# A change to a kernel

A Trainium2 kernel in Tile. Each change is traced through the code before it is run; then its result is given, and at the end why.

## The inputs

From the reference program:

~~~python
D_MODEL = 1024
BATCH = 1
SEQ = 256
DEPTH = 1
D_MIX = D_MODEL
HEAD_DIM = 64
NSA_HEADS = 8
NSA_KV_HEADS = 2
NSA_WIDTH = NSA_HEADS * HEAD_DIM
KV_W = NSA_KV_HEADS * HEAD_DIM
CONV_GROUPS = 8
CONV_WIDTH = D_MIX - NSA_WIDTH
CONV_K = 3
CMP_BLK = 32
CMP_STRIDE = 16
SEL_BLK = 64
SEL_TOPN = 8
WINDOW = 512
Q_BLK = 64
FORCE_SCORE = 1e4
REL_BUCKETS = 32
REL_MAX_DIST = 128
PEER_HEADS = 8
PEER_NKEYS = 128
PEER_EXPERTS = PEER_NKEYS * PEER_NKEYS
PEER_QDIM = 128
PEER_TOPK = 16
PEER_CHUNK = 128
EPS = 1e-6
IN_SIZES = (NSA_WIDTH, KV_W, KV_W, KV_W, KV_W, KV_W, KV_W, NSA_HEADS * 3,
            CONV_WIDTH, CONV_WIDTH, CONV_WIDTH)
IN_COLS = sum(IN_SIZES)
SPLIT_POINTS = tuple(int(v) for v in np.cumsum(IN_SIZES)[:-1])
ATT_HEADS = 8
ATT_HEAD_DIM = 128
ATT_WIDTH = ATT_HEADS * ATT_HEAD_DIM
MOBA_BLOCK = 256
MOBA_TOPK = 3
Q_CHUNK = 128
ROPE_THETA = 500000.0
ROPE_DIM = ATT_HEAD_DIM // 4
GDN_HEADS = 8
GDN_KDIM = 128
GDN_VDIM = 128
GDN_KWIDTH = GDN_HEADS * GDN_KDIM
def setup_inputs(seed=0):
    out = dict(first_inputs(seed))
    for name, value in second_inputs(seed + 1).items():
        if name != "x":
            out[name + "_2"] = value
    return out
def setup_inputs(seed=0):
    import zlib
    import numpy as np
    out = dict(_drawn_inputs(seed))
    spreads = {}
    factors = {'ln_ffn_g': 2.837, 'cmp_pe_k': 8.0, 'norm_attn_g': 3.153, 'norm_conv_g': 3.226}
    for name, (base, spread) in spreads.items():
        noise = np.random.default_rng([zlib.crc32(name.encode()), seed]).standard_normal(out[name].shape)
        drawn = base * np.exp(spread * noise) if base else spread * noise
        out[name] = __import__('jax').numpy.asarray(drawn.astype(out[name].dtype))
    for name, factor in factors.items():
        out[name] = (out[name] * factor).astype(out[name].dtype)
    return out
~~~

## The kernel

This version passes the check below. Parts that the changes do not touch are left out, as marked.

~~~python
import numpy as np
from contextlib import ExitStack
import concourse.bass as bass
import concourse.tile as tile
from concourse import mybir
from concourse._compat import with_exitstack
F32 = mybir.dt.float32
F32R = mybir.dt.float32r
F16 = mybir.dt.float16
I32 = mybir.dt.int32
U32 = mybir.dt.uint32
AF = mybir.ActivationFunctionType
ALU = mybir.AluOpType
AX = mybir.AxisListType
PSUM = bass.MemoryType.PSUM
EPS = 1e-6
NEG = -1e30
class Loads:
    def __init__(self, eng, pool, order, ahead, tag):
        self.eng, self.pool, self.order, self.n, self.tag = eng, pool, order, ahead, tag
        self.loaded = self.used = 0
        self.cap = len(order)
        self.t = {}
    def fill(self):
        while self.loaded < min(self.used + self.n, self.cap):
            t = self.pool.tile([128, 1024], F32, tag=self.tag, name=self.tag)
            self.eng.dma_start(t, self.order[self.loaded])
            self.t[self.loaded] = t
            self.loaded += 1
    def next(self):
        self.fill()
        t = self.t.pop(self.used)
        self.used += 1
        return t
class Splits:
    def __init__(self, nc, loads, pool, ahead):
        self.nc, self.loads, self.pool, self.n = nc, loads, pool, ahead
        self.eng = nc.vector
        self.cut = self.used = 0
        self.hl = {}
        self.part = None
        self.alt = {}
    def upper(self, n=3):
        if self.part is None and self.cut < min(self.used + n, len(self.loads.order)):
            t = self.loads.next()
            h, l = self.alt[self.cut]() if self.cut in self.alt else [self.pool.tile([128, 1024], F32R, tag=n, name=n) for n in ("wh", "wl")]
            self.nc.scalar.copy(h, t)
            self.part = t, h, l
    def fill(self, n=None):
        n = self.n if n is None else n
        while self.cut < min(self.used + n, len(self.loads.order)):
            self.upper(n)
            t, h, l = self.part
            self.eng.tensor_tensor(l, t, h.bitcast(F32), op=ALU.subtract)
            self.hl[self.cut] = (h, l)
            self.cut += 1
            self.part = None
            self.loads.fill()
    def take(self, n):
        self.fill(n)
        r = [self.hl.pop(self.used + i) for i in range(n)]
        self.used += n
        return r
    def next(self):
        self.fill(1)
        r = self.hl.pop(self.used)
        self.used += 1
        self.fill()
        return r
class Robin:
    def __init__(self, width):
        self.active, self.queue, self.width = [], [], width
    def add(self, gen):
        self.queue.append(gen)
    def step(self):
        if self.queue and len(self.active) < self.width:
            self.active.append(self.queue.pop(0))
        for g in list(self.active):
            try:
                next(g)
            except StopIteration:
                self.active.remove(g)
        return bool(self.active or self.queue)
    def drain(self):
        while self.step():
            pass
def split3(nc, out, pairs, mid=None):
    n = len(pairs)
    for i, ((wh, wl), (xh, xl)) in enumerate(pairs):
        if mid is not None:
            mid(i)
        nc.tensor.matmul(out, lhsT=wh, rhs=xh, start=(i == 0), stop=False)
        nc.tensor.matmul(out, lhsT=wh, rhs=xl, start=False, stop=False)
        nc.tensor.matmul(out, lhsT=wl, rhs=xh, start=False, stop=(i == n - 1))
@with_exitstack
def tile_block(ctx, tc, a, VEC, out):
    nc = tc.nc
    V, S, P, T = nc.vector, nc.scalar, nc.gpsimd, nc.tensor
    ctx.enter_context(tc.manual_schedule())
    const = ctx.enter_context(tc.tile_pool(reuse_waits="tile", name="const", bufs=1))
    raw = ctx.enter_context(tc.tile_pool(reuse_waits="tile", name="raw", bufs=4))
    spl = ctx.enter_context(tc.tile_pool(reuse_waits="tile", name="spl", bufs=3))
    act = ctx.enter_context(tc.tile_pool(reuse_waits="tile", name="act", bufs=1))
    mmp = ctx.enter_context(tc.tile_pool(reuse_waits="tile", name="mmp", bufs=2, space=PSUM))
    xT = act.tile([128, 8, 256], F32, name="xT")
    vec = const.tile([128, a["vec"].shape[1]], F32, name="vec")
    blobs = {"vec": vec}
    def vc(name, i=0, n=None):
        b, o, w = VEC[name]
        return blobs[b][:, o + i:o + i + (w - i if n is None else n)]
    cn = vc
    ones = const.tile([128, 128], F32, name="ones")
    epst = const.tile([128, 1], F32, name="epst")
    V.memset(ones, 1.0)
    V.memset(epst, EPS)
    hH = act.tile([128, 8, 256], F32R, name="hH")
    hL = act.tile([128, 8, 256], F32R, name="hL")
    modT = const.tile([128, 48], F32, name="modT")
# ... lines 119 to 121 left out
    nsa = ph1.enter_context(tc.tile_pool(reuse_waits="tile", name="nsa", bufs=1))
    n2 = ph1.enter_context(tc.tile_pool(reuse_waits="tile", name="n2", bufs=2))
    mp = ExitStack()
    modp = mp.enter_context(tc.tile_pool(reuse_waits="tile", name="modp", bufs=1))
    modr = mp.enter_context(tc.tile_pool(reuse_waits="tile", name="modr", bufs=8))
    crow = modp.tile([1, 1024], F32, name="crow")
# ... lines 128 to 136 left out
    cb_ = modp.tile([128, 1024], F32, name="cb_")
    def warm(ps, n):
        for _ in range(n):
            T.matmul(ps[:, 0:128], lhsT=ones, rhs=ones, start=True, stop=True)
    for i in range(2):
        ps = mmp.tile([128, 512], F32, tag="mm", name="cps_")
# ... lines 143 to 145 left out
    def col_sums(ps, sq, first, last):
        for tt in range(2):
            T.matmul(ps[:, tt:tt + 1], lhsT=sq[:, 128 * tt:128 * tt + 128], rhs=ones[:, 0:1], start=first and tt == 0, stop=last,
                     skip_group_check=True)
    def spread(out, r, dg):
        for tt in range(2):
            V.tensor_scalar(dg[:, tt], cn("ident"), r[:, tt:tt + 1], None, op0=ALU.mult)
        T.matmul(out, lhsT=ones, rhs=dg.rearrange("p t k -> p (t k)"), start=True, stop=True)
    def rstd(ps, n, out):
        r = n2.tile([128, 2], F32, tag="rcol", name="rcol")
        S.activation(r, ps, AF.Sqrt, bias=epst, scale=1.0 / n)
        V.reciprocal(r, r)
        spread(out, r, n2.tile([128, 2, 128], F32, tag="rs", name="dg", bufs=1))
    def mod_col():
        if m1.used == 48:
            return
        u = ordr[m1.used]
        t = m1.next()
        V.tensor_tensor_reduce(t, t, cb_, 1.0, 0.0, ALU.mult, ALU.add, modT[:, u:u + 1])
        m1.fill()
    kall = nsa.tile([128, 528], F32, name="kall")
    zc = nsa.tile([128, 4, 258], F32, name="zc")
    vrep = nsa.tile([16, 128], F32, name="vrep")
    for t in (kall, zc, vrep):
        V.memset(t, 0.0)
    pooled = []
    def pool_mod():
        u = ordr[m1.used]
        m1.n = 0
        t = m1.next()
        P.tensor_tensor(t, t, cb_, op=ALU.mult)
        pooled.append((t, u))
    def sum_mod():
        t, u = pooled.pop(0)
        S.activation(t, t, AF.Copy, accum_out=modT[:, u:u + 1])
        m1.n = 8 - len(pooled)
        m1.fill()
    A1 = const.tile([128, 8], F32, name="A1")
    A2 = const.tile([128, 8], F32, name="A2")
    b1p = const.tile([128, 8], F32, name="b1p")
    sq = nsa.tile([128, 8, 256], F32, tag="sq", name="sq")
    xr = nsa.tile([128, 8, 256], F32, tag="xr", name="xr")
    nsav = nsa.tile([128, a["nsav"].shape[1]], F32, name="nsav")
    blobs["nsav"] = nsav
    cw1 = nsa.tile([128, 2, 16, 64], F32, tag="cw1", name="cw1")
    bias = nsa.tile([128, 8, 256], F32, name="bias")
    S.activation(sq, xT, AF.Square)
    V.tensor_scalar(b1p, vc("bmod", 8, 8), 1.0, None, op0=ALU.add)
    ps = mmp.tile([128, 256], F32, tag="mm", name="ss")
    warm(ps, 6)
    for k in range(8):
        col_sums(ps, sq[:, k], k == 0, k == 7)
    def spare():
        t = nsa.tile([128, 2, 1024], F32R, tag="cw1", name="wx")
        return t[:, 0], t[:, 1]
    ws.alt[2] = spare
    w1.n = 0
    ws.eng = P
    ws.fill(2)
    ws.eng = V
    ws.fill(3)
    mod_col()
    mod_col()
    pb = mmp.tile([128, 256], F32, tag="mm", name="rbc")
    rs = n2.tile([128, 256], F32, tag="aff2", name="rs", bufs=1)
    rstd(ps[:, 0:2], 1024, pb)
    S.copy(rs, pb)
    for k in range(2):
        P.tensor_tensor(xr[:, k], xT[:, k], rs, op=ALU.mult)
    for k in range(8):
        while m1.used < 2 * k + 2:
            mod_col()
        V.tensor_scalar(A1[:, k:k + 1], modT[:, 8 + k:9 + k], b1p[:, k:k + 1], vc("lnmix", k, 1), op0=ALU.add, op1=ALU.mult)
        V.tensor_tensor(modT[:, k:k + 1], modT[:, k:k + 1], vc("bmod", k, 1), op=ALU.add)
        t = n2.tile([128, 256], F32, tag="aff", name="aff")
        S.activation(t, xr[:, k], AF.Identity, bias=modT[:, k:k + 1], scale=A1[:, k:k + 1])
        S.copy(hH[:, k], t)
        (V if k == 7 else P).tensor_tensor(hL[:, k], t, hH[:, k].bitcast(F32), op=ALU.subtract)
        if k < 6:
            P.tensor_tensor(xr[:, k + 2], xT[:, k + 2], rs, op=ALU.mult)
    w1.n = 4
    w1.fill()
    hooks, marks = [], {3, 7}
    def half_way(i):
        if i in marks:
            for f in hooks:
                f()
    def unit_T(parts=None, ps=None):
        H, L = ws.next()
        ps = mmp.tile([128, 256], F32, tag="mm", name="pj") if ps is None else ps
        split3(nc, ps, [((H[:, 128 * k:128 * k + 128], L[:, 128 * k:128 * k + 128]), x) for k, x in enumerate(parts or h_parts)], half_way)
        return ps
    def units_T(outs, parts, between=None, order=None):
        hl = ws.take(len(outs))
        for k in order or range(8):
            xh, xl = parts[k]
            if between is not None:
                between(k)
            for ps, (H, L) in zip(outs, hl):
                wh, wl = H[:, 128 * k:128 * k + 128], L[:, 128 * k:128 * k + 128]
                T.matmul(ps, lhsT=wh, rhs=xh, start=(k == (order or [0])[0]), stop=False)
                T.matmul(ps, lhsT=wh, rhs=xl, start=False, stop=False)
                T.matmul(ps, lhsT=wl, rhs=xh, start=False, stop=(k == (order or [7])[-1]))
        ws.fill(1)
    h_parts = [(hH[:, k], hL[:, k]) for k in range(8)]
    kcT = nsa.tile([128, 2, 256], F32, name="kcT")
    qT = nsa.tile([128, 4, 256], F32, name="qT")
    vN = nsa.tile([128, 2, 256], F32, name="vN")
    gT = nsa.tile([24, 256], F32, name="gT")
    gN = nsa.tile([128, 2, 24], F32, name="gN")
    oc = nsa.tile([128, 4, 256], F32, name="oc")
    oa = nsa.tile([128, 4, 256], F32, name="oa")
    sqcm = nsa.tile([128, 8, 256], F32, tag="sq", name="sqcm")
    sqc, sqm = sqcm[:, 0:4], sqcm[:, 4:8]
    px = ph1.enter_context(tc.tile_pool(reuse_waits="tile", name="px", bufs=2, space=PSUM))
    def proj():
        o2 = [mmp.tile([128, 256], F32, tag="mm", name="pj") for _ in range(2)] + [px.tile([128, 256], F32, tag="o", name="pj")]
        scr = px.tile([128, 128], F32, tag="t", name="scr")
        units_T(o2, h_parts, lambda k: warm(scr, 12 if k == 0 else 5 if k > 1 else 0))
        for i in range(2):
            S.copy(kcT[:, i], o2[i])
        yield
        S.activation(gT, o2[2][0:24], AF.Tanh, scale=0.5)
        yield
        for m in range(4):
            S.activation(qT[:, m], unit_T(), AF.Copy, scale=0.125)
            if m == 2:
                for tt in range(2):
                    pt = px.tile([128, 24], F32, tag="s1", name="pg", bufs=1)
                    T.transpose(pt, gT[:, 128 * tt:128 * tt + 128], cn("ident")[0:24, 0:24])
                    V.tensor_scalar(gN[:, tt], pt, 0.5, 0.5, op0=ALU.mult, op1=ALU.add)
            yield
        for i in range(2):
            S.copy(kall[:, 256 * i:256 * i + 256], unit_T())
            yield
        ps = [px.tile([128, 256], F32, tag=t, name="pv", bufs=1) for t in ("s1", "s0")]
        for u in range(2):
            H, L = ws.next()
            for tt in range(2):
                s = slice(128 * tt, 128 * tt + 128)
                for kk in range(4):
                    k = 4 * u + kk
                    cs = slice(256 * kk, 256 * kk + 256)
                    T.matmul(ps[tt], lhsT=hH[:, k, s], rhs=H[:, cs], start=(k == 0), stop=False)
                    T.matmul(ps[tt], lhsT=hH[:, k, s], rhs=L[:, cs], start=False, stop=False)
                    T.matmul(ps[tt], lhsT=hL[:, k, s], rhs=H[:, cs], start=False, stop=(k == 7))
                half_way(3 + 4 * tt)
            if u == 1:
                for tt in range(2):
                    S.copy(vN[:, tt], ps[tt])
            yield
        for i in range(4):
            ccs = n2.tile([128, 256], F32, tag="cc", name="cc")
            S.copy(ccs, unit_T())
            yield
            V.tensor_tensor(zc[:, i, 2:258], unit_T(), ccs, op=ALU.mult)
            yield
            y = n2.tile([128, 256], F32, tag="y", name="y")
            w = lambda j: vc("convw", 3 * i + j, 1)
            V.tensor_scalar(y, zc[:, i, 2:258], w(2), None, op0=ALU.mult)
            V.scalar_tensor_tensor(y, zc[:, i, 1:257], w(1), y, ALU.mult, ALU.add)
            V.scalar_tensor_tensor(y, zc[:, i, 0:256], w(0), y, ALU.mult, ALU.add)
            V.tensor_tensor(oc[:, i], unit_T(), y, op=ALU.mult)
            yield
            S.activation(sqc[:, i], oc[:, i], AF.Square)
    kcmp = kall[:, 512:528]
    PcT = nsa.tile([128, 2, 128], F32, name="PcT")
    Vbd = nsa.tile([128, 4, 128], F32, name="Vbd")
    def compress():
        for i, (w2, pen) in enumerate((("wk2", "pek"), ("wv2", "pev"))):
            blk = n2.tile([128, 2, 16, 15], F32, tag="blk", name="blk")
            for g in range(2):
                src = kcT[64 * g:64 * g + 64, i]
                for u in range(2):
                    win = bass.AP(tensor=src.tensor, offset=src.offset + u, ap=[src.ap[0], [2, 16], [16, 15]])
                    pe = vc(pen)[64 * g:64 * g + 64, u:32:2]
                    V.tensor_tensor(blk[64 * u:64 * u + 64, g], win, pe.unsqueeze(2).to_broadcast([64, 16, 15]), op=ALU.add)
                yield
            ps = px.tile([64, 2, 16], F32, tag="t", name="cps")
            for j in range(16):
                T.matmul(ps[:, :, 0:15], lhsT=cw1[:, i, j], rhs=blk[:, :, j], start=(j == 0), stop=(j == 15))
            yield
            gl = n2.tile([128, 16], F32, tag="gl", name="gl")
            for g in range(2):
                S.activation(gl[64 * g:64 * g + 64, 0:15], ps[:, g, 0:15], AF.Gelu_apprx_tanh)
            yield
            if i == 0:
                p2 = px.tile([128, 16], F32, tag="t", name="cp2")
                T.matmul(p2[:, 0:15], lhsT=vc(w2), rhs=gl[:, 0:15], start=True, stop=True)
                yield
                V.tensor_copy(kcmp[:, 0:15], p2[:, 0:15])
            else:
                p2 = px.tile([16, 128], F32, tag="t", name="cp3")
                T.matmul(p2[0:15], lhsT=gl[:, 0:15], rhs=vc(w2), start=True, stop=True)
                yield
                V.tensor_copy(vrep[0:15], p2[0:15])
                p3 = px.tile([128, 128], F32, tag="t", name="cp4")
                T.matmul(p3, lhsT=cn("rep")[0:16], rhs=vrep, start=True, stop=True)
                yield
                V.tensor_tensor(Vbd, cn("hm").rearrange("p (m c) -> p m c", m=4), p3.unsqueeze(1).to_broadcast([128, 4, 128]), op=ALU.mult)
    def cmp_attn():
        while units[0] < 6:
            yield
        for tt in range(2):
            ps = [px.tile([128, 4, 16], F32, tag="t", name="sc") for _ in range(2)]
            for h in range(8):
                p0 = 64 * (h // 4)
                T.matmul(ps[h // 4][:, h % 4], lhsT=qT[p0:p0 + 64, h % 4, 128 * tt:128 * tt + 128], rhs=kcmp[p0:p0 + 64],
                         start=True, stop=True)
            if tt == 0:
                start_heads()
            yield
            e = n2.tile([128, 8, 16], F32, tag="ce", name="ce")
            m = n2.tile([128, 8, 1], F32, tag="cm", name="cm")
            for g in range(2):
                V.tensor_tensor(e[:, 4 * g:4 * g + 4], ps[g], vc("cbias", 128 * tt + 64 * g, 64).rearrange("p (h n) -> p h n", h=4), op=ALU.add)
            V.tensor_reduce(m, e, axis=AX.X, op=ALU.max)
            V.tensor_tensor(e, e, m.to_broadcast([128, 8, 16]), op=ALU.subtract)
            S.activation(e, e, AF.Exp)
            yield
            V.tensor_reduce(m, e, axis=AX.X, op=ALU.add)
            V.reciprocal(m, m)
            V.scalar_tensor_tensor(m, gN[:, tt].rearrange("p (h b) -> p h b", b=3)[:, :, 0:1], cn("rowm")[:, tt:tt + 1], m, ALU.mult, ALU.mult)
            V.tensor_tensor(e, e, m.to_broadcast([128, 8, 16]), op=ALU.mult)
            pt = px.tile([128, 128], F32, tag="o", name="ct")
            T.transpose(pt, e.rearrange("p h n -> p (h n)"), cn("ident"))
            yield
            S.copy(PcT[:, tt], pt)
    ops = {}
    def head(h):
        m, g = h % 4, h // 4
        p0 = 64 * g
        while units[0] < 8:
            yield
        s1 = px.tile([128, 512], F32, tag="s1", name="s1", bufs=1)
        s0 = px.tile([128, 256], F32, tag="s0", name="s0", bufs=1)
        ks = kall[p0:p0 + 64, 0:512]
        T.matmul(s1, lhsT=qT[p0:p0 + 64, m, 128:256], rhs=ks, start=True, stop=True)
        T.matmul(s0, lhsT=qT[p0:p0 + 64, m, 0:128], rhs=ks.rearrange("p (b k) -> p b k", b=2)[:, :, 0:128], start=True, stop=True)
        yield
        e1 = n2.tile([128, 2, 256], F32, tag="e1", name="e1")
        e0 = n2.tile([128, 2, 128], F32, tag="e0", name="e0")
        mx = n2.tile([128, 4], F32, tag="mx", name="mx")
        sm = n2.tile([128, 4], F32, tag="sm", name="sm")
        for b in range(2):
            V.tensor_tensor_reduce(e0[:, b], s0[:, 128 * b:128 * b + 128], bias[:, h, 128:256], 1.0, NEG, ALU.add, ALU.max, mx[:, b:b + 1])
            V.tensor_tensor_reduce(e1[:, b], s1[:, 256 * b:256 * b + 256], bias[:, h], 1.0, NEG, ALU.add, ALU.max, mx[:, 2 + b:3 + b])
        V.tensor_scalar(mx, mx, -1.0, None, op0=ALU.mult)
        marked["scores"] += 1
        yield
        for b in range(2):
            S.activation(e0[:, b], e0[:, b], AF.Exp, bias=mx[:, b:b + 1], accum_out=sm[:, b:b + 1])
            S.activation(e1[:, b], e1[:, b], AF.Exp, bias=mx[:, 2 + b:3 + b], accum_out=sm[:, 2 + b:3 + b])
        yield
        V.reciprocal(sm, sm)
        V.tensor_tensor(sm.rearrange("p (t b) -> p t b", t=2), sm.rearrange("p (t b) -> p t b", t=2), gN[:, :, 3 * h + 1:3 * h + 3], op=ALU.mult)
        for b in range(2):
            V.tensor_scalar(e0[:, b], e0[:, b], sm[:, b:b + 1], None, op0=ALU.mult)
            V.tensor_scalar(e1[:, b], e1[:, b], sm[:, 2 + b:3 + b], None, op0=ALU.mult)
        yield
        t0 = px.tile([128, 2, 256], F32, tag="t", name="t0")
        t1 = px.tile([128, 2, 128], F32, tag="t", name="t1")
        for b in range(2):
            T.transpose(t0[:, b, 0:128], e0[:, b], cn("ident"))
            T.transpose(t0[:, b, 128:256], e1[:, b, 0:128], cn("ident"))
            T.transpose(t1[:, b], e1[:, b, 128:256], cn("ident"))
        yield
        p0t = n2.tile([128, 2, 256], F32, tag="p0", name="p0t")
        p1t = n2.tile([128, 2, 128], F32, tag="p1", name="p1t")
        S.copy(p0t, t0)
        V.tensor_copy(p1t, t1)
        marked["copies"] += 1
        yield
        if g == 0:
            ops[m] = px.tile([128, 256], F32, tag="o", name="ops")
            T.matmul(ops[m], lhsT=Vbd[:, m], rhs=PcT.rearrange("p t k -> p (t k)"), start=True, stop=False, skip_group_check=True)
        o = ops[m]
        for b in range(2):
            vs = lambda kt: vN[:, kt, 128 * b + 64 * g:128 * b + 64 * g + 64]
            last = (b == 1 and g == 1)
            T.matmul(o[p0:p0 + 64], lhsT=vs(0), rhs=p0t[:, b], start=False, stop=False, skip_group_check=True)
            T.matmul(o[p0:p0 + 64, 128:256], lhsT=vs(1), rhs=p1t[:, b], start=False, stop=last, skip_group_check=True)
        yield
        if g == 1:
            S.copy(oa[:, m], ops.pop(m))
            S.activation(sqm[:, m], oa[:, m], AF.Square)
    marked = {"scores": 0, "copies": 0, "heads": 0}
    mix = {}
    def counted(g):
        yield from g
        marked["heads"] += 1
    def norm_conv():
        while marked["scores"] < 8:
            yield
        ps = px.tile([128, 256], F32, tag="s0", name="ss", bufs=1)
        for i in range(4):
            col_sums(ps, sqc[:, i], i == 0, i == 3)
        yield
        while marked["copies"] < 8:
            yield
        S.activation(dum, epst, AF.Sqrt)
        ssa[0] = px.tile([128, 256], F32, tag="o", name="ssa")
        for i in range(3):
            col_sums(ssa[0], sqm[:, i], i == 0, False)
        r = px.tile([128, 256], F32, tag="s1", name="rc", bufs=1)
        rstd(ps[:, 0:2], 512, r)
        sum_mod()
        sum_mod()
        yield
        yield from halves(oc, 4, r, [(hH[:, k], hL[:, k]) for k in range(4, 8)])
    def halves(src, k0, r, hl):
        last = None
        for k in range(5):
            if k < 4:
                t = n2.tile([128, 256], F32, tag="aff", name="aff")
                V.scalar_tensor_tensor(t, src[:, k], vc("nmix", k0 + k, 1), r, ALU.mult, ALU.mult)
                S.copy(hl[k][0], t)
            if last is not None:
                V.tensor_tensor(hl[k - 1][1], last, hl[k - 1][0].bitcast(F32), op=ALU.subtract)
            last = t
            yield
    ssa = [None]
    dum = const.tile([128, 1], F32, name="dum")
    rr = Robin(1)
    def start_heads():
        marks.clear()
        marks.update((3, 7))
        rr.width = 3
        for m in range(4):
            rr.add(counted(head(m)))
            rr.add(counted(head(m + 4)))
    def beside():
        rr.step()
        units[1] += 1
        if units[0] > 9 and m1.used < 34 and (units[1] % 2 == 0 or units[0] < 14):
            mod_col()
    units = [0, 0]
    hooks.append(beside)
    for _ in proj():
        units[0] += 1
        n = units[0]
        if n == 1:
            nc.sync.dma_start(nsav, a["nsav"])
            for i in range(2):
                nc.sync.dma_start(cw1[:, i], a["cw1"][i])
            nc.sync.dma_start(bias, a["rbias"])
        if n == 3:
            marks.clear()
            marks.update((3, 7))
            rr.add(compress())
            rr.add(cmp_attn())
        if n == 5:
            m1.cap = 48
            m1.fill()
        if n == 8:
            ws.eng = P
    rr.active.append(norm_conv())
    ws.fill(3)
    for _ in range(6):
        pool_mod()
    while marked["heads"] < 8:
        rr.step()
    rr.drain()
    hooks.clear()
    ahl = nsa.tile([128, 2, 4, 256], F32R, tag="xr", name="ahl")
    col_sums(ssa[0], sqm[:, 3], False, True)
    ra = px.tile([128, 256], F32, tag="s0", name="ra", bufs=1)
    rstd(ssa[0][:, 0:2], 512, ra)
    sum_mod()
    sum_mod()
    parts = [(ahl[:, 0, k], ahl[:, 1, k]) for k in range(4)]
    for _ in halves(oa, 0, ra, parts):
        pass
    parts += [(hH[:, k], hL[:, k]) for k in range(4, 8)]
    ws.alt[ws.used + 3] = spare
    sq2 = nsa.tile([128, 8, 256], F32, tag="sq", name="sq2")
    banks = [(mmp, "mm", None), (mmp, "mm", None), (px, "s1", 1), (px, "t", None), (px, "t", None)]
    def bank(k):
        p, tag, b = banks[k % 5]
        return p.tile([128, 256], F32, tag=tag, name="pj", **({"bufs": b} if b else {}))
    o8 = [bank(k) for k in range(3)]
    units_T(o8, parts, None, [4, 5, 6, 7, 0, 1, 2, 3])
    ss2 = px.tile([128, 256], F32, tag="o", name="ss2")
    sum_mod()
    sum_mod()
    for k in range(8):
        if 3 <= k + 2 < 8:
            o8.append(unit_T(parts, bank(k + 2)))
        V.tensor_tensor(modT[:, 16 + k:17 + k], modT[:, 16 + k:17 + k], vc("bmod", 16 + k, 1), op=ALU.add)
        V.scalar_tensor_tensor(xT[:, k], o8[k], modT[:, 16 + k:17 + k], xT[:, k], ALU.mult, ALU.add)
        S.activation(sq2[:, k], xT[:, k], AF.Square)
        if k > 1:
            col_sums(ss2, sq2[:, k - 2], k == 2, False)
        while m1.used < min(36 + 2 * k, 48):
            mod_col()
    col_sums(ss2, sq2[:, 6], False, False)
    V.tensor_tensor(modT[:, 24:48], modT[:, 24:48], vc("bmod", 24, 24), op=ALU.add)
    V.scalar_tensor_tensor(A2, modT[:, 32:40], 1.0, vc("lnffn"), ALU.add, ALU.mult)
    col_sums(ss2, sq2[:, 7], False, True)
    rs2 = px.tile([128, 256], F32, tag="s0", name="rs2", bufs=1)
    rstd(ss2[:, 0:2], 1024, rs2)
    warm(px.tile([128, 128], F32, tag="o", name="scr"), 0)
    prev = None
    for k in range(9):
        if k < 8:
            t = n2.tile([128, 256], F32, tag="aff", name="aff")
            V.scalar_tensor_tensor(t, xT[:, k], A2[:, k:k + 1], rs2, ALU.mult, ALU.mult)
            S.activation(hH[:, k], t, AF.Identity, bias=modT[:, 24 + k:25 + k])
        if prev is not None:
            V.scalar_tensor_tensor(hL[:, k - 1], prev, modT[:, 23 + k:24 + k], hH[:, k - 1].bitcast(F32), ALU.add, ALU.subtract)
        prev = t
    q2 = [mmp.tile([128, 256], F32, tag="mm", name="pj") for _ in range(2)]
    units_T(q2, h_parts)
    mp.close()
    ph1.close()
    NK = 128
    NA = 29
    HALF = 64
    GS = 1024.0
    NA_SEG = [16 // (i + 1) for i in range(8)]
    SEG = [sum(NA_SEG[:i]) for i in range(9)]
    NC = SEG[8] + 8
    pe_ = ExitStack()
    ou = ExitStack()
    pk_p = pe_.enter_context(tc.tile_pool(reuse_waits="tile", name="pk_p", bufs=1))
    actp = pe_.enter_context(tc.tile_pool(reuse_waits="tile", name="actp", bufs=NA + 1))
    dsp = ctx.enter_context(tc.tile_pool(name="dsp", bufs=1, space=bass.MemoryType.DRAM))
    dact = dsp.tile([HALF - NA, 128, 256], F32, name="dact")
    wp = pe_.enter_context(tc.tile_pool(reuse_waits="tile", name="wp", bufs=2))
    gps = pe_.enter_context(tc.tile_pool(reuse_waits="tile", name="gps", bufs=2, space=PSUM))
    G = pk_p.tile([128, HALF, 256], F32, name="G")
    iT = pk_p.tile([128, 2, 256], F16, name="iT")
    gB = pk_p.tile([128, 2, 256], F16, name="gB")
    iota2 = pk_p.tile([128, 128, 2], F16, name="iota2")
    V.tensor_copy(iota2, cn("iota").unsqueeze(2).to_broadcast([128, 128, 2]))
    ro = ExitStack()
    rp1 = ro.enter_context(tc.tile_pool(reuse_waits="tile", name="rp1", bufs=1))
    rp2 = ro.enter_context(tc.tile_pool(reuse_waits="tile", name="rp2", bufs=2))
    rps = ro.enter_context(tc.tile_pool(reuse_waits="tile", name="rps", bufs=1, space=PSUM))
    pk = [actp.tile([128, 2, 128], F32, tag="act", name="pk") for _ in range(4)]
    qp = [actp.tile([128, 256], F32, tag="act", name="qp") for _ in range(8)]
    for i in range(4):
        nc.sync.dma_start(pk[i], a["pk"][:, 256 * i:256 * i + 256].rearrange("p (h k) -> p h k", h=2))
    pu = [a["pu"][j] for j in range(NK)]
    pv = [a["pv"][j] for j in range(NK)]
    seq = []
    for half in range(2):
        j0 = half * HALF
        ahead = NA if half else HALF
        seq += [("u", j0 + j) for j in range(ahead)]
        seq.append(("g", half))
        for j in range(HALF):
            seq.append(("v", j0 + j))
            if ahead + j < HALF:
                seq.append(("u", j0 + ahead + j))
    ul = Loads(nc.sync, raw, [pu[j] if k == "u" else pv[j] for k, j in seq if k != "g"], 4, "raw")
    us = Splits(nc, ul, spl, 2)
    for h in range(2):
        S.copy(qp[h], q2[h])
    us.eng = V
    for h in range(2, 8):
        if h == 7:
            us.fill(1)
        ps = unit_T()
        if h == 7:
            us.fill(2)
        S.copy(qp[h], ps)
    scs = {}
    def scores(tt):
        ts_ = slice(128 * tt, 128 * tt + 128)
        for p in range(2):
            for hh in range(2):
                ps = rps.tile([128, 4, 128], F32, tag=f"sc{p}{hh}", name="rsc")
                for h4 in range(4):
                    h = 4 * hh + h4
                    T.matmul(ps[:, h4], lhsT=qp[h][64 * p:64 * p + 64, ts_], rhs=pk[h // 2][64 * p:64 * p + 64, h % 2], start=True, stop=True)
                    scs[tt, h, p] = ps[:, h4]
    def top16(chains, n):
        wks = [rp2.tile([128, n], F32, tag="wk", name="wk") for _ in chains]
        for (s, v, x) in chains:
            V.max(v[:, 0:8], s)
        for (s, v, x) in chains:
            V.max_index(x[:, 0:8], v[:, 0:8], s)
        for (s, v, x), wk in zip(chains, wks):
            V.match_replace(wk, v[:, 0:8], s, NEG)
        for (s, v, x), wk in zip(chains, wks):
            V.max(v[:, 8:16], wk)
        for (s, v, x), wk in zip(chains, wks):
            V.max_index(x[:, 8:16], v[:, 8:16], wk)
    def routing(tt):
        ts_ = slice(128 * tt, 128 * tt + 128)
        v16 = rp1.tile([128, 8, 2, 16], F32, tag="v16", name="v16")
        ix = rp1.tile([128, 8, 2, 16], U32, tag="ix", name="ix")
        for h in range(8):
            top16([(scs[tt, h, p], v16[:, h, p], ix[:, h, p]) for p in range(2)], 128)
            yield 2.0, 0.0
        if tt == 0:
            scores(1)
        xf = rp1.tile([128, 8, 2, 16], F32, tag="xf", name="xf")
        V.tensor_copy(xf, ix)
        V.tensor_scalar(xf[:, :, 0], xf[:, :, 0], 128.0, None, op0=ALU.mult)
        yield 0.4, 0.0
        cs = rp1.tile([128, 8, NC], F32, tag="cs", name="cs")
        ce = rp1.tile([128, 8, NC], F32, tag="ce", name="ce")
        for dst, src in ((cs, v16), (ce, xf)):
            for i in range(8):
                n = NA_SEG[i]
                V.tensor_tensor(dst[:, :, SEG[i]:SEG[i] + n], src[:, :, 1, 0:n], src[:, :, 0, i:i + 1].to_broadcast([128, 8, n]), op=ALU.add)
            V.tensor_tensor(dst[:, :, SEG[8]:NC], src[:, :, 0, 8:16], src[:, :, 1, 0:1].to_broadcast([128, 8, 8]), op=ALU.add)
            yield 1.0, 0.0
        tv = rp1.tile([128, 8, 16], F32, tag="tv", name="tv")
        tx = rp1.tile([128, 8, 16], U32, tag="tx", name="tx")
        txf = rp1.tile([128, 8, 16], F32, tag="txf", name="txf")
        for h in range(0, 8, 2):
            top16([(cs[:, i], tv[:, i], tx[:, i]) for i in (h, h + 1)], NC)
            yield 1.3, 0.0
        V.tensor_copy(txf, tx)
        gt = rp1.tile([128, 8, 16], F32, tag="gt", name="gt")
        sm = rp1.tile([128, 8, 1], F32, tag="sm", name="sm")
        V.tensor_tensor(gt, tv, tv[:, :, 0:1].to_broadcast([128, 8, 16]), op=ALU.subtract)
        yield 0.4, 0.0
        ev = rp1.tile([128, 8, 16], F32, tag="ev", name="ev")
        eqs = []
        for h in range(8):
            eq = rp2.tile([128, 16, NC], F32, tag="eq", name="eq")
            V.tensor_tensor(eq, cn("iota")[:, 0:NC].unsqueeze(1).to_broadcast([128, 16, NC]),
                            txf[:, h].unsqueeze(2).to_broadcast([128, 16, NC]), op=ALU.is_equal)
            P.tensor_tensor(eq, eq, ce[:, h].unsqueeze(1).to_broadcast([128, 16, NC]), op=ALU.mult)
            if h == 0:
                S.activation(gt, gt, AF.Exp)
            eqs.append(eq)
            yield 0.9, 1.85
            if h:
                V.tensor_reduce(ev[:, h - 1], eqs.pop(0), axis=AX.X, op=ALU.add)
                yield 0.9, 0.0
        V.tensor_reduce(sm, gt, axis=AX.X, op=ALU.add)
        V.reciprocal(sm, sm)
        V.tensor_tensor(gt, gt, sm.to_broadcast([128, 8, 16]), op=ALU.mult)
        yield 0.6, 0.0
        V.tensor_reduce(ev[:, 7], eqs.pop(0), axis=AX.X, op=ALU.add)
        yield 0.9, 0.0
        yield 0.3, 0.0
        pe = gps.tile([128, 128], F32, tag="g", name="pe")
        pg = gps.tile([128, 128], F32, tag="g", name="pg")
# ... lines 690 to 692 left out
        ei = rp1.tile([128, 128], I32, tag="ei", name="ei")
        e2 = rp1.tile([128, 2, 128], I32, tag="e2", name="e2")
# ... lines 695 to 698 left out
        r1 = rp1.tile([128, 128], F32, tag="r1", name="r1")
# ... lines 700 to 703 left out
    def gates(half, tt):
        built = made = None
        for b in range(18):
# ... lines 707 to 709 left out
            if built is not None:
                A8, Bk, t0 = built
                ps = gps.tile([128, 8, HALF], F32, tag="g", name="gp")
# ... lines 713 to 716 left out
            if b < 16:
                t0 = 128 * tt + 8 * b
                A8 = wp.tile([128, 4, 128, 2], F16, tag="A8", name="A8")
                B8 = wp.tile([128, 4, HALF, 2], F16, tag="B8", name="B8")
                Bk = wp.tile([128, 2, 4, HALF, 2], F16, tag="Bk", name="Bk")
                def bc(x, n):
                    return x[:, t0:t0 + 8].rearrange("p (q b) -> p q b", b=2).unsqueeze(2).to_broadcast([128, 4, n, 2])
# ... lines 724 to 729 left out
    def aux0():
        scores(0)
        yield 0.1, 0.0
        for tt in range(2):
            yield from routing(tt)
            yield from gates(0, tt)
    def aux1():
        for tt in range(2):
            yield from gates(1, tt)
    acts, wgt, wts = {}, {}, {}
    def gated(j):
        w = wp2.tile([128, 256], F32, tag="w", name="w")
        V.tensor_tensor(w, acts.pop(j), G[:, j % HALF], op=ALU.mult)
        wgt[j] = w
    def parts(j):
        w = wgt.pop(j)
        wh = wp2.tile([128, 256], F32R, tag="whh", name="whh")
        wl = wp2.tile([128, 256], F32R, tag="wll", name="wll")
        S.copy(wh, w)
        V.tensor_tensor(wl, w, wh.bitcast(F32), op=ALU.subtract)
        wts[j] = (wh, wl)
    clk = dict(pe=0.0, dve=0.0, pool=0.0)
    state = dict(aux=aux0())
    def run_aux():
        while state["aux"] is not None and clk["dve"] < clk["pe"] + SLACK:
            c = next(state["aux"], None)
            if c is None:
                state["aux"] = None
                break
            now = clk["pe"]
            clk["dve"] = max(clk["dve"], now) + c[0]
            if c[1]:
                clk["pool"] = max(clk["pool"], now, clk["dve"]) + c[1]
    def mid_aux(i):
        if i != 4:
            return
        clk["pe"] += 1.31
        run_aux()
    def pick():
        now = clk["pe"]
        if state["aux"] is not None and max(clk["pool"], now) + 2.35 <= now + AHEAD:
            clk["pool"] = max(clk["pool"], now) + 2.35
            return P
        clk["dve"] = max(clk["dve"], now) + 1.14
        return V
    SLACK, AHEAD = 1.0, 4.0
    for kind, j in seq:
        if kind == "u":
            us.eng = pick()
            H, L = us.next()
            ps = mmp.tile([128, 256], F32, tag="mm", name="au")
            split3(nc, ps, [((H[:, 128 * k:128 * k + 128], L[:, 128 * k:128 * k + 128]), x) for k, x in enumerate(h_parts)], mid_aux)
            if NA <= j < HALF:
                t = wp.tile([128, 256], F32, tag="out", name="aout", bufs=3)
                S.activation(t, ps, AF.Gelu_apprx_tanh)
                nc.scalar.dma_start(dact[j - NA], t)
            else:
                t = actp.tile([128, 256], F32, tag="act", name="act")
# ... lines 788 to 791 left out
        elif kind == "g":
# ... lines 793 to 795 left out
            if j == 0:
                ro.close()
                wp2 = pe_.enter_context(tc.tile_pool(reuse_waits="tile", name="wp2", bufs=2))
                outp = ou.enter_context(tc.tile_pool(reuse_waits="tile", name="outp", bufs=1, space=PSUM, side="right"))
                po = [outp.tile([128, 2, 256], F32, name=f"po{i}") for i in range(4)]
        else:
# ... lines 802 to 810 left out
            if j + NA < HALF:
                acts[j + NA] = actp.tile([128, 256], F32, tag="act", name="act")
                nc.sync.dma_start(acts[j + NA], dact[j])
            wh, wl = wts.pop(j)
            H, L = us.next()
# ... lines 816 to 825 left out
    b2 = ctx.enter_context(tc.tile_pool(reuse_waits="tile", name="b2", bufs=1))
    ring = ctx.enter_context(tc.tile_pool(reuse_waits="tile", name="ring", bufs=1))
    def big(name, i, dt=F32):
        return ring.tile([128, 2048], dt, tag=f"big{i}", name=name)
    def heads(t):
        return t.rearrange("p (h t) -> p h t", h=8)
    w3 = ctx.enter_context(tc.tile_pool(reuse_waits="tile", name="w3", bufs=2))
    blk2 = b2.tile([128, a["blk2"].shape[1]], F32, name="blk2")
# ... lines 834 to 838 left out
    wpre = b2.tile([128, 8], F32, name="wpre")
# ... lines 840 to 842 left out
    nmp = nm.enter_context(tc.tile_pool(reuse_waits="tile", name="nmp", bufs=3))
    S.activation(dum, epst, AF.Sqrt)
    sA = mmp.tile([128, 256], F32, tag="mm", name="sA")
    sB = mmp.tile([128, 256], F32, tag="mm", name="sB")
    for k in range(8):
        V.scalar_tensor_tensor(xT[:, k], po[k // 2][:, k % 2], modT[:, 40 + k:41 + k], xT[:, k], ALU.mult, ALU.add)
        q1 = nmp.tile([128, 256], F32, tag="q1", name="q1")
        q2 = nmp.tile([128, 256], F32, tag="q2", name="q2")
# ... lines 851 to 855 left out
    qs = ctx.enter_context(tc.tile_pool(reuse_waits="tile", name="qs", bufs=2, space=PSUM))
    r1 = b2.tile([128, 256], F32, name="r1")
    r12 = nmp.tile([128, 256], F32, tag="r12", name="r12", bufs=1)
# ... lines 859 to 865 left out
    for k in range(8):
        t = nmp.tile([128, 256], F32, tag="aff", name="aff")
# ... lines 868 to 875 left out
    TU = ring.tile([128, 8, 2, 2, 128], F32, tag="TU", name="TU")
    Tm, Um = TU[:, :, :, 0], TU[:, :, :, 1]
    bv = big("bv", 6).rearrange("p (h t d) -> p h t d", h=8, t=2)
    R = b2.tile([128, 256], F32, name="R")
    RC = b2.tile([128, 2, 128], F32, name="RC")
    bC = b2.tile([128, 2, 32], F32, name="bC")
    MA = b2.tile([128, 8, 2, 384], F32, name="MA")
    se = ExitStack()
    sep = se.enter_context(tc.tile_pool(reuse_waits="tile", name="sep", bufs=1))
    sel = sep.tile([128, 24, 128], F32R, name="sel")
    RH = sep.tile([128, 256], F32R, name="RH")
    RL = sep.tile([128, 256], F32R, name="RL")
# ... lines 888 to 890 left out
    dsc = ctx.enter_context(tc.tile_pool(name="dsc", bufs=1, space=bass.MemoryType.DRAM))
    dM = dsc.tile([16, 128, 128], F32, name="dM")
    dT = dsc.tile([128, 2, 256], F32, name="dT")
    small = ExitStack()
    sp = small.enter_context(tc.tile_pool(reuse_waits="tile", name="sp", bufs=1))
    rows = lambda nm: sp.tile([8, 256], F32, name=nm)
    x_, u_, z_, z2, p_ = [rows(n) for n in ("x_", "u_", "z_", "z2", "p_")]
    bT = sp.tile([64, 256], F32, name="bT")
    ea = sp.tile([8, 1], F32, name="ea")
# ... lines 900 to 927 left out
        for tt in range(2):
            s = slice(128 * tt, 128 * tt + 128)
            V.tensor_tensor_scan(R[0:8, s], ones[0:8], p_[:, s], 0.0, ALU.mult, ALU.add)
    ssq = qs.tile([128, 256], F32, tag="a", name="ssq")
    def conv_unit(ch):
        ps = unit_T()
        w = lambda j: vc("convw2", 4 * ch + j, 1)
        y = w3.tile([128, 256], F32, tag="y", name="y", bufs=3)
        S.activation(y, ps, AF.Copy, scale=w(3))
        for j in (2, 1, 0):
            d = 3 - j
            V.scalar_tensor_tensor(y[:, d:256], ps[:, 0:256 - d], w(j), y[:, d:256], ALU.mult, ALU.add)
        ws.upper()
        return y
    late = []
    def silu(dst, y):
        th = w3.tile([128, 256], F32, tag="th", name="th")
        S.activation(th, y, AF.Tanh)
        V.scalar_tensor_tensor(dst, th, 1.0, y, ALU.add, ALU.mult)
    def sum_sq(h, i, z):
        q1 = w3.tile([128, 256], F32, tag="q1", name="q1", bufs=3)
        S.activation(q1, kq[h][:, i], AF.Square)
        late.append(lambda: T.matmul(ssq, lhsT=vc(z, 8 - h, 128), rhs=q1, start=(h == 0 and i == 0), stop=(h == 7 and i == 1)))
    rr_ = sp.tile([128, 256], F32, name="rr_")
    def key_rows():
# ... lines 953 to 961 left out
        for tt in range(2):
            s = slice(128 * tt, 128 * tt + 128)
            pt = qs.tile([128, 192], F32, tag="c", name="pt2")
# ... lines 965 to 969 left out
    def gdn_head(h):
        gb = qs.tile([128, 256], F32, tag="a", name="gb")
        rb = qs.tile([128, 2, 256], F32, tag="b", name="rb")
        s1 = qs.tile([128, 2, 128], F32, tag="a", name="gs1")
        s0 = qs.tile([128, 2, 256], F32, tag="b", name="gs0")
# ... lines 975 to 978 left out
        T.matmul(s0, lhsT=kq[h][:, 0, 0:128], rhs=kq[h], start=True, stop=True)
        yield
        e = sep.tile([128, 3, 128], F32, tag="e", name="e", bufs=2)
        dc = w3.tile([128, 1], F32, tag="dc", name="dc")
# ... lines 983 to 988 left out
        e2 = sep.tile([128, 2, 384], F32, tag="e2", name="e2")
# ... lines 990 to 992 left out
        for c, src, tt in ((0, s0[:, :, 0:128], 0), (1, s1, 1), (2, s0[:, :, 128:256], 0)):
# ... lines 994 to 997 left out
    def v_head(h, vt):
        pt = qs.tile([128, 2, 128], F32, tag="a", name="vt")
        for tt in range(2):
            T.transpose(pt[:, tt], vt[:, 128 * tt:128 * tt + 128], cn("ident"))
        V.tensor_tensor(bv[:, h], pt, bC[:, :, h:h + 1].to_broadcast([128, 2, 128]), op=ALU.mult)
    inv, atp = ExitStack(), ExitStack()
    iv = {}
    def open_inv():
        small.close()
        se.close()
        iv["p"] = inv.enter_context(tc.tile_pool(reuse_waits="tile", name="ivp", bufs=1))
        iv["w"] = inv.enter_context(tc.tile_pool(reuse_waits="tile", name="ivw", bufs=2))
        iv["a"] = atp.enter_context(tc.tile_pool(reuse_waits="tile", name="atp", bufs=2))
    def invert():
        p = iv["p"]
        D_ = p.tile([128, 16, 16], F32, name="D_")
        TT = p.tile([128, 2, 16, 16], F32, name="TT")
        pr_ = p.tile([128, 256], F32, name="pr_")
# ... lines 1016 to 1038 left out
        def blocks(l, q):
            cl = iv["w"].tile([128, 2, 2, 128], F32, tag="cl", name="cl")
            for i in range(2):
                P.tensor_tensor(cl[:, i], MA[:, 2 * q + i, 0, 0:256].rearrange("p (t d) -> p t d", t=2),
                                vc("lv", 128 * l, 128).unsqueeze(1).to_broadcast([128, 2, 128]), op=ALU.mult)
            return cl
        nxt = blocks(0, 0)
        for l in range(3):
            for q in range(4):
# ... lines 1048 to 1051 left out
                px_ = qs.tile([128, 2, 2, 128], F32, tag="a", name="lx")
# ... lines 1053 to 1055 left out
                xs = iv["w"].tile([128, 2, 2, 128], F32, tag="xs", name="xs")
                S.copy(xs, px_)
                yield
                pu_ = qs.tile([128, 2, 2, 128], F32, tag="b", name="lu")
# ... lines 1060 to 1062 left out
                if l < 2:
                    pt_ = qs.tile([128, 2, 2, 128], F32, tag="b", name="lt")
# ... lines 1065 to 1070 left out
    def gdn_out(h):
        uu = iv["w"].tile([128, 2, 128], F32, tag="uu", name="uu", bufs=3)
        p1 = qs.tile([128, 128], F32, tag="a", name="p1")
# ... lines 1074 to 1077 left out
        p2 = qs.tile([128, 128], F32, tag="b", name="p2")
# ... lines 1079 to 1082 left out
        p3 = qs.tile([128, 128], F32, tag="a", name="p3")
# ... lines 1084 to 1087 left out
        po_ = qs.tile([128, 2, 128], F32, tag="b", name="po_")
# ... lines 1089 to 1093 left out
        for tt in range(2):
            jk = w3.tile([128, 128], F32, tag="jk", name="jk")
            S.activation(jk, bv[:, h, tt], AF.Square, accum_out=gss[:, 2 * h + tt:2 * h + tt + 1])
    gss = b2.tile([128, 16], F32, name="gss")
    def norm_b(h):
# ... lines 1099 to 1102 left out
        for tt in range(2):
            V.tensor_scalar(bv[:, h, tt], bv[:, h, tt], gss[:, 2 * h + tt:2 * h + tt + 1], None, op0=ALU.mult)
        yield
        pt = qs.tile([128, 256], F32, tag="c", name="gt2")
        for tt in range(2):
# ... lines 1108 to 1112 left out
    def rope():
        prev = None
        for g in range(4):
            for x in (qa, ka):
                xs_ = x[0:32, 2 * g:2 * g + 2]
                sw = iv["a"].tile([32, 2, 256], F32, tag="sw", name="sw")
# ... lines 1119 to 1132 left out
    def att_head(h):
        while len(roped) <= h // 2:
            yield
        s = qs.tile([128, 384], F32, tag="c", name="as")
# ... lines 1137 to 1139 left out
        e = iv["a"].tile([128, 384], F32, tag="ae", name="ae", bufs=3)
        mx = w3.tile([128, 4], F32, tag="amx", name="amx", bufs=3)
# ... lines 1142 to 1154 left out
        pt = qs.tile([128, 384], F32, tag="c", name="ap")
# ... lines 1156 to 1158 left out
        pT = iv["a"].tile([128, 384], F32, tag="apT", name="apT")
# ... lines 1160 to 1163 left out
        o = qs.tile([128, 256], F32, tag="c", name="ao")
# ... lines 1165 to 1168 left out
    def two_part(dst, src, hs):
        for h in hs:
            S.activation(dst[0][:, h], src[:, h], AF.Copy, scale=0.5)
            V.scalar_tensor_tensor(dst[1][:, h], src[:, h], 0.5, dst[0][:, h].bitcast(F32), ALU.mult, ALU.subtract)
            yield
    def silu_gate(z):
        ps = unit_T()
        t = w3.tile([128, 256], F32, tag="th", name="th")
        S.activation(t, ps, AF.Tanh, scale=0.5)
        V.scalar_tensor_tensor(z, t, 1.0, ps, ALU.add, ALU.mult)
        ws.upper()
    gd, at, misc = Robin(1), Robin(1), Robin(1)
    pace = [(0, 0, 0), (1, 1, 1)]
    def slot(i=1):
        for r, n in zip((gd, at, misc), pace[i]):
            for _ in range(n):
                r.step()
    hooks.append(lambda: slot(0))
    marks.clear()
    marks.add(4)
    recip1()
    misc.add(decay())
# ... lines 1191 to 1233 left out
    for n in range(2):
        ps = [mmp.tile([128, 512], F32, tag="mm", name="pva") for _ in range(2)]
        for u in range(4):
            H, L = ws.next()
# ... lines 1238 to 1249 left out
        for tt in range(2):
            S.copy(va[:, tt, 512 * n:512 * n + 512], ps[tt])
    at.width = 3
# ... lines 1253 to 1257 left out
    for h in range(9):
        y = conv_unit(16 + h) if h < 8 else None
        if prev is not None:
            vt = w3.tile([128, 256], F32, tag="vt", name="vt")
# ... lines 1262 to 1282 left out
    alp = inv.enter_context(tc.tile_pool(reuse_waits="tile", name="alp", bufs=1))
    aH, aL = heads(big("aH", 4, F32R)), alp.tile([128, 8, 256], F32R, name="aL")
    at.width = 1
# ... lines 1286 to 1289 left out
    def first_out():
        for k in range(8):
            V.scalar_tensor_tensor(xT[:, k], xT[:, k], vc("lnfin", k, 1), r1, ALU.mult, ALU.mult)
            yield
# ... lines 1294 to 1302 left out
    def branch(xh, xl):
        H, L = ws.next()
        ps = mmp.tile([128, 256], F32, tag="mm", name="br")
        split3(nc, ps, [((H[:, 128 * k:128 * k + 128], L[:, 128 * k:128 * k + 128]), (xh[:, k], xl[:, k])) for k in range(8)], half_way)
        return ps
# ... lines 1308 to 1316 left out
    mHL = ring.tile([128, 2, 8, 256], F32R, tag="TU", name="mHL")
    mH, mL = mHL[:, 0], mHL[:, 1]
    x3n = big("x3n", 6).rearrange("p (t d) -> p t d", t=2)
    def transposed():
        for k in range(8):
            pt = qs.tile([128, 2, 128], F32, tag="c", name="xt")
            for tt in range(2):
                T.transpose(pt[:, tt], xT[:, k, 128 * tt:128 * tt + 128], cn("ident"))
            yield
            S.copy(x3n[:, :, 128 * k:128 * k + 128], pt)
            yield
# ... lines 1328 to 1330 left out
    fin = ctx.enter_context(tc.tile_pool(reuse_waits="tile", name="fin", bufs=2))
    postw = fin.tile([128, 1024], F32, name="postw", bufs=1)
    nc.gpsimd.dma_start(postw, bass.AP(tensor=a["postw"].tensor, offset=a["postw"].offset, ap=[[0, 128], [1, 1024]]))
    for k in range(8):
        t = w3.tile([128, 256], F32, tag="y", name="ob", bufs=3)
# ... lines 1336 to 1342 left out
    st = fin.tile([128, 2, 2], F32, name="st")
    rf = fin.tile([128, 2], F32, name="rf")
    pw = {}
    S.activation(dum, epst, AF.Sqrt)
    for n in range(2):
        pf = [qs.tile([128, 512], F32, tag="ab"[n], name="pf") for _ in range(2)]
        ns = slice(512 * n, 512 * n + 512)
        for u in range(4):
            H, L = ws.next()
# ... lines 1352 to 1359 left out
        for tt in range(2):
            jk = fin.tile([128, 512], F32, tag="jk", name="jk")
            S.activation(jk, pf[tt], AF.Square, accum_out=st[:, tt, n:n + 1])
            pw[tt, n] = fin.tile([128, 512], F32, tag=f"pw{tt}{n}", name="pw", bufs=1)
            V.tensor_tensor(pw[tt, n], pf[tt], postw[:, ns], op=ALU.mult)
    for tt in range(2):
# ... lines 1366 to 1373 left out
def _t_unit(w, cols):
    k = w.shape[0] // 128
    n = len(cols)
    u = w[:, cols].reshape(k, 128, n).transpose(1, 0, 2)
    if n < 128:
        u = np.concatenate([u, np.zeros((128, k, 128 - n), w.dtype)], axis=2)
    return u.reshape(128, k * 128)
def _n_units(w, c0, n):
    k = w.shape[0] // 128
    per = 1024 // n
    u = w[:, c0:c0 + n].reshape(k // per, per, 128, n).transpose(0, 2, 1, 3)
    return [u[i].reshape(128, 1024) for i in range(k // per)]
def _col(v):
    return v.reshape(-1, 128).T
def _bucket(dist):
    n = np.maximum(dist, 0)
    lr = np.log(np.maximum(n, 1).astype(np.float32) / np.float32(16)) / np.float32(np.log(128 / 16))
    large = 16 + (lr * np.float32(16)).astype(np.int32)
    return np.where(n < 16, n, np.minimum(large, 31))
VEC = {}
def _vec(blob, parts):
    off = 0
    for name, a in parts:
        VEC[name] = (blob, off, a.shape[1])
        off += a.shape[1]
    return np.concatenate([a.astype(np.float32, copy=False) for _, a in parts], axis=1)
def layout(inp):
    g = {k: np.asarray(v) for k, v in inp.items()}
    f32 = np.float32
    L = {}
# ... lines 1404 to 1436 left out
    def tu(base, i):
        return _t_unit(w2, r(base + 128 * i, base + 128 * i + 128))
# ... lines 1439 to 1452 left out
    def cw1(a):
        return a.reshape(16, 2, 64, 64).transpose(1, 2, 0, 3).reshape(128, 1024)
    L["cw1"] = np.stack([cw1(g["cmp_wk1"][0]), cw1(g["cmp_wv1"][0])])
    z = np.zeros((64, 64), f32)
    def bd(a):
        return np.block([[a, z], [z, a]])
    def pe(a):
        return np.concatenate([a.T, a.T], axis=0)
# ... lines 1461 to 1519 left out
def kernel(**inputs):
    import concourse.bacc as _bacc
    from concourse.bass_utils import run_bass_kernel_spmd as _run
    nc = _bacc.Bacc("TRN2", target_bir_lowering=False, num_devices=1)
    arrays = layout(inputs)
    aps = {n: nc.dram_tensor(n, v.shape, mybir.dt.from_np(v.dtype), kind="ExternalInput").ap() for n, v in arrays.items()}
    out = nc.dram_tensor("out", (256, 1024), F32, kind="ExternalOutput").ap()
    with tile.TileContext(nc) as tc:
        tile_block(tc, aps, VEC, out)
    r = _run(nc, [arrays], core_ids=[0])
    return r.results[0]["out"].reshape(1, 256, 1024)
~~~

## The check

Each version is built for the chip and then run in the instruction-level simulator with its race detector on. The run must end, and the outputs must be finite and agree with the reference within bounds. A version can fail by a data race, a semaphore race, a deadlock, NaN or inf, wrong values, a read of memory that it has not written, or a refusal by the build. The simulator fills memory that was never written with NaN and refuses most reads of bytes that still belong to an earlier tile. Tile gives a tile its slot at its first write; tiles of one tag take their slots in the order in which the code first writes them, while other ready work may be reordered; a deadlock over slots is found when the kernel is built.

## Change 1, to the kernel above

~~~diff
--- before.py
+++ after.py
@@ -489,7 +489,7 @@
             for i in range(2):
                 nc.sync.dma_start(cw1[:, i], a["cw1"][i])
             nc.sync.dma_start(bias, a["rbias"])
-        if n == 3:
+        if n == 4:
             marks.clear()
             marks.update((3, 7))
             rr.add(compress())
~~~

### Trace

1. There is one hunk. `if n == 3:` becomes `if n == 4:`. The body re-sets `marks` to (3, 7), then queues `compress()` and `cmp_attn()` on `rr`. The move affects when those generators, and the heads that `start_heads` queues, emit work: PSUM tags "t", "o", "s1", "s0" of `px`, and tiles kcT, cw1, kcmp, Vbd, PcT, qT, kall, vN, sqm. No shape or operand changes.

2. `marks`: it starts as `hooks, marks = [], {3, 7}`, and the moved update writes the same set, so `beside` fires twice per unit either way. `beside` increments `units[1]` even with an empty `rr`, so the `mod_col` calls and their m1 order stay the same.

3. The yields of `proj` are n=1 (kcT), 2 (gT), 3 to 6 (q, m=0..3), 7 and 8 (kall), 9 and 10 (vN units), and 11 to 22 (four times three conv units). With the old line 19 units follow the add, giving 38 `rr` steps; with the new line 18 units follow, giving 36. Steps are numbered from the add.

4. Count of `compress` at width 1: i=0 has five yields, i=1 has six, and step 12 builds Vbd and ends. `cmp_attn` enters at step 13. Steps 11 and 12 now fall in the second vN unit, and step 13 in the first conv unit, where `units[0]` is 10, so `while units[0] < 6` does not spin. The inputs nsav and cw1 are loaded at n=1 and kcT is copied before n=1; all come earlier still relative to their readers.

5. Do "s1" and "s0" (bufs=1) clash between `pg`, `pv` and the heads? `pg` is in the m=2 unit. `pv` is written in units 9 and 10, and its copies `S.copy(vN[:, tt], ps[tt])` are emitted before yield 10. Step 13 calls `start_heads`; head 0 first writes s1 and s0 at step 14. Formerly that was the `half_way(3 + 4 * tt)` with tt=1 of the second vN unit, just ahead of those copies. Now it is in the first conv unit, after them. The wait for the slot points only backwards, so no cycle arises here.

6. Relative schedule: `cmp_attn` runs steps 13 to 19, with PcT's second copy at 19. A head takes seven yields and ends on its eighth call. Starts and ends under width 3: h0 14–21, h4 15–22, h1 20–27, h5 22–29, h2 23–30, h6 28–35, h3 30–37, h7 31–38. Head 0 reads PcT and Vbd at step 20, after 19 and 12. The order between these generators is the same as before, so tags "t", "o", e0, e1, mx and sm are first written in the same mutual order. The conv units use mm, "cc" and "y", which none of them shares.

7. The end differs. Formerly all eight heads ended at step 38, inside `proj`, and `norm_conv` ran alone. Now `proj` ends after step 36 with h3 and h7 alive, and `rr.active.append(norm_conv())` gives [h3, h7, norm_conv]. Can `norm_conv` read sqm before it is written?

8. Step 37: h3 stops, h7 emits its "o" matmuls, and `norm_conv` sees scores = 8 (h7's second call was step 32) and sums sqc into "s0". The last `S.activation(sqc[:, i]...` was emitted when `proj` finished. The prior s0 tile, h7's, was read at step 32, so the slot's readers are behind it.

9. Step 38: the list copy runs h7 first, which emits `S.copy(oa[:, m], ops.pop(m))` and the Square into sqm[3]. Then `norm_conv` has copies = 8 (reached at step 36) and sums sqm[0..2], written by h4, h5 and h6 at 22, 29 and 35. `ssa` is a "o" tile; with two slots it follows ops[2], read at step 35, while ops[3] holds the other. `rc` on "s1" follows h7's s1, read at 32. The group in ssa is in its own tile, and two live tiles have separate banks, so its `start` does not clear ops[3]'s bits; the Trainium skill limits that clear to one bank and its quadrants.

10. `sum_mod` needs six entries in `pooled`. The six `pool_mod()` calls precede `while marked["heads"] < 8`, so the first pop comes after them. `halves` overwrites hH[4..7] from step 39, after every h_parts matmul was emitted. sqm[3] is summed after `rr.drain()`. The loop ends, as heads = 8 at step 38.

11. Weighing: no fault was met. The riskiest new access is `norm_conv` reading sqm while heads are still alive; it is closed by `while marked["copies"] < 8`, which opens only at step 36, after h6 ended at 35. The arithmetic is unchanged. The forecast is that the version passes.

Verdict before the run: it passes the check (chance of passing: 95 in 100).

### Result

The version passed the check.

## Why change 1 passed

A near version deadlocked:

~~~text
DeadlockException: Deadlock detected!
Tile s0_804 (needed by I-806, InstMatmult from kernel.py::384) is waiting for a slot of tag 's0' (without tag= or offset=, a tile's tag is its name) of pool 'px' (bufs=1); all of that tag's slots are held by pv_736.
Tile raw_845 (needed by I-846, InstDMACopy from kernel.py::27) is waiting for a slot of tag 'raw' (without tag= or offset=, a tile's tag is its name) of pool 'raw' (bufs=4); all of that tag's slots are held by raw_646, raw_684, raw_741, raw_782.
If the tiles on a line above must be live at the same time, raise bufs= for their tag or give some of them another tag.
  line 1527, in kernel: with tile.TileContext(nc) as tc:
~~~

From that version to this one:

~~~diff
--- before.py
+++ after.py
@@ -353,5 +353,5 @@
                 T.matmul(ps[h // 4][:, h % 4], lhsT=qT[p0:p0 + 64, h % 4, 128 * tt:128 * tt + 128], rhs=kcmp[p0:p0 + 64],
                          start=True, stop=True)
-            if tt == 1:
+            if tt == 0:
                 start_heads()
             yield
@@ -490,7 +490,7 @@
                 nc.sync.dma_start(cw1[:, i], a["cw1"][i])
             nc.sync.dma_start(bias, a["rbias"])
-        if n == 3:
+        if n == 4:
             marks.clear()
-            marks.update((2, 4, 7))
+            marks.update((3, 7))
             rr.add(compress())
             rr.add(cmp_attn())
~~~

The place most likely to break is `px` tags "s1" and "s0" (bufs=1), shared by the `pv` pair and `head`. TensorE runs in emitted order here. A head's `s0` emitted before the last `pv` matmuls waits for `S.copy(vN[:, tt], ps[tt])`, which needs those later matmuls.

Near version, counted from the add at n=3: three steps per unit through units 4–8 give 15. Step 16, in the first vN unit at i=7, is `cmp_attn`'s tt=1, so `start_heads` runs and resets `marks` to (3, 7). Step 17 then falls at i=3 of the second vN unit, between the tt=0 and tt=1 matmuls. `s1` can be freed, since its `pv` is complete, but `s0` cannot. That fits the message: s0_804 waits on pv_736. The raw_845 line is likely a knock-on.

Here the add at `if n == 4:` with two steps per unit puts steps 11 and 12 in the second vN unit. `start_heads` comes at 13 and head 0 at 14, in the first conv unit, after both copies are emitted.

The earlier kernel put head 0 at i=7 of the second vN unit, after all `pv` matmuls, so it was also safe. The deciding rule comes from the code and the message.

On a chip. No chip run of this version is shown, and a pass in the simulator leaves that open.

The trace in hindsight. The forecast was right. Step 5 decided it: it placed head 0's first s1 and s0 writes after the `vN` copies. The counts of 12 `compress` steps, 13 to 19 for `cmp_attn`, and heads ending at 37 and 38 recount correctly. One false phrase, step 10: "after every h_parts matmul was emitted"; `units_T(q2, h_parts)` and the later `unit_T()` calls still read `hH`, by design after it is rewritten. Only the projection's matmuls come before. The pass settles, for the simulator, the doubt of steps 7 to 9 about `norm_conv` overlapping h3 and h7. No step rested on left-out lines.

To carry over. When a change moves the step at which interleaved generators start, recount the steps to the exact hook position and check that no single-buffer tile is requested on an in-order engine between the accumulating matmuls of the tile that holds its slot.
